# A change to a kernel

A Trainium2 kernel in Tile. Each change is traced through the code before it is run; then its result is given, and at the end why.

## The inputs

From the reference program:

~~~python
D_MODEL = 1024
BATCH = 1
SEQ = 1024
DEPTH = 1
DEC_BATCH = 1
DEC_SEQ = 2048
PAST_LEN = 128
GRID_W = 64
N_MEM = 256
HEAD_DIM = 64
N_HEADS = 8
N_KV_HEADS = 2
ATTN_W = N_HEADS * HEAD_DIM
KV_W = N_KV_HEADS * HEAD_DIM
POOL_W = 256
POOL_WINDOWS = (2, 4, 8, 16)
POOL_GROUP = POOL_W // len(POOL_WINDOWS)
N_XHEADS = 4
XATTN_W = N_XHEADS * HEAD_DIM
MIX_W = POOL_W + ATTN_W + XATTN_W
IN_W = 2 * POOL_W + 2 * ATTN_W + 2 * KV_W + 2 * XATTN_W
Q_BLOCK = 128
ROPE_THETA = 10000.0
ROPE_PAIRS = HEAD_DIM // 4
EPS = 1e-6
kernel_name = "hybrid_pool_gqa_memory_encoder"
SPLITS = [int(i) for i in np.cumsum([POOL_W, POOL_W, ATTN_W, KV_W, KV_W, ATTN_W, XATTN_W])]
_drawn_inputs = setup_inputs
def setup_inputs(seed: int = 0) -> dict:
    key = jax.random.key(seed)
    ks = jax.random.split(key, 16)
    f32 = jnp.float32
    def gain(k, shape):
        return 1.0 + 0.02 * jax.random.normal(k, shape, f32)
    return {
        "x_prompt": jax.random.normal(ks[0], (BATCH, SEQ, D_MODEL), f32),
        "x_sample": jax.random.normal(ks[1], (DEC_BATCH, DEC_SEQ, D_MODEL), f32),
        "mem_prompt": jax.random.normal(ks[2], (BATCH, N_MEM, D_MODEL), f32),
        "mem_sample": jax.random.normal(ks[3], (DEC_BATCH, N_MEM, D_MODEL), f32),
        "norm_pre": gain(ks[4], (DEPTH, D_MODEL)),
        "norm_post": gain(ks[5], (DEPTH, D_MODEL)),
        "w_in": jax.random.normal(ks[6], (DEPTH, D_MODEL, IN_W), f32) * D_MODEL ** -0.5,
        "pool_w": jax.random.normal(ks[7], (DEPTH, len(POOL_WINDOWS), POOL_GROUP, POOL_GROUP), f32) * POOL_GROUP ** -0.5,
        "pool_scale": 1.0 + 0.1 * jax.random.normal(ks[8], (DEPTH, POOL_W), f32),
        "q_norm": gain(ks[9], (DEPTH, HEAD_DIM)),
        "k_norm": gain(ks[10], (DEPTH, HEAD_DIM)),
        "mem_norm": gain(ks[11], (DEPTH, D_MODEL)),
        "w_mem_kv": jax.random.normal(ks[12], (DEPTH, D_MODEL, 2 * XATTN_W), f32) * D_MODEL ** -0.5,
        "w_out": jax.random.normal(ks[13], (DEPTH, MIX_W, D_MODEL), f32) * MIX_W ** -0.5,
    }
def setup_inputs(seed=0):
    import zlib
    import numpy as np
    out = dict(_drawn_inputs(seed))
    spreads = {}
    factors = {'norm_pre': 2.757, 'norm_post': 3.824, 'q_norm': 8.0, 'k_norm': 8.0, 'mem_norm': 8.0}
    for name, (base, spread) in spreads.items():
        noise = np.random.default_rng([zlib.crc32(name.encode()), seed]).standard_normal(out[name].shape)
        drawn = base * np.exp(spread * noise) if base else spread * noise
        out[name] = __import__('jax').numpy.asarray(drawn.astype(out[name].dtype))
    for name, factor in factors.items():
        out[name] = (out[name] * factor).astype(out[name].dtype)
    return out
~~~

## The kernel

This version passes the check below. Parts that the changes do not touch are left out, as marked.

~~~python
from contextlib import ExitStack
import concourse.bass as bass
import concourse.tile as tile
from concourse import mybir
from concourse.masks import make_identity
F32 = mybir.dt.float32
F32R = mybir.dt.float32r
AF = mybir.ActivationFunctionType
ALU = mybir.AluOpType
AX = mybir.AxisListType
PSUM = bass.MemoryType.PSUM
DRAM = bass.MemoryType.DRAM
D = 1024
NC = D // 128
EPS = 1e-6
NMEM = 256
SEQS = (("prompt", 1024), ("sample", 2048))
WINDOWS = (2, 4, 8, 16)
def encoder(ctx, tc, I, O):
    nc = tc.nc
    dram = ctx.enter_context(tc.tile_pool(name="scratch", bufs=1, space=DRAM))
    def scratch(name, shape):
        return dram.tile(shape, F32, name=name, tag=name)
    blocks = [(s, b) for s, (_, T) in enumerate(SEQS) for b in range(T // 512)]
    DQ = {}
    DQX = {}
    DG = {}
# ... lines 28 to 32 left out
        for kind in range(4):
            DG[s, b, kind] = scratch(f"dg{s}_{b}_{kind}", [128, 4, 2, 128])
    DP = [scratch(f"dp{s}", [128, 2, T]) for s, (_, T) in enumerate(SEQS)]
    DK = [scratch(f"dk{s}", [2, 3, 64, T]) for s, (_, T) in enumerate(SEQS)]
    DV = [scratch(f"dv{s}", [2, 128, T // 128, 64]) for s, (_, T) in enumerate(SEQS)]
    DKM = scratch("dkm", [2, 2, 64, 2, 2, NMEM])
    DVM = [scratch(f"dvm{s}", [128, 2, 4, 64]) for s in range(2)]
    const = ctx.enter_context(tc.tile_pool(name="const", bufs=1))
    ident = const.tile([128, 128], F32, name="ident")
    make_identity(nc, ident)
    mhalf = const.tile([128, 8], F32, name="mhalf")
    nc.vector.memset(mhalf, -0.5)
    def rsqrt(pool, ss, n, count, tag):
        r = pool.tile([128, n], F32, name="rs", tag=tag)
        nc.vector.tensor_scalar(out=r, in0=ss, scalar1=1.0 / count, scalar2=EPS,
                                op0=ALU.mult, op1=ALU.add)
        nc.gpsimd.tensor_tensor(out=r, in0=r, in1=mhalf[:, 0:n], op=ALU.pow)
        return r
    def split(hi, lo, src):
        nc.scalar.copy(out=hi, in_=src)
        nc.vector.tensor_tensor(out=lo, in0=src, in1=hi.bitcast(F32), op=ALU.subtract)
    KH, DH, DL, V = [], [], [], []
    K2, lanes32, rows64 = [], [], []
    def open_early():
        for kind in range(2):
            KH.append(early.tile([128, 2048], F32R, name=f"KH{kind}"))
        DH.append(early.tile([128, 2048], F32R, name="DH0"))
        DL.append(early.tile([128, 2048], F32R, name="DL0"))
        K2.append(early.tile([128, 2, 2, NMEM], F32R, name="K2"))
        lanes32.extend(early.tile([128, 32], F32, name=f"top{n}") for n in range(2))
        rows64.extend(early.tile([128, 512], F32R, name=f"rows{n}") for n in range(2))
        for t in lanes32:
            nc.vector.memset(t, 0.0)
        for t in rows64:
            nc.vector.memset(t.bitcast(F32), 0.0)
    has_K, has_V = set(), set()
    def load_K(s, kind, tiles, which):
        if (s, kind, which) in has_K:
            return
        has_K.add((s, kind, which))
        if kind == 2:
            nc.sync.dma_start(out=K2[0].bitcast(F32), in_=DKM[s].rearrange("j d c x m -> (j d) c x m"))
            return
        for h in range(2):
            for a in range(0, SEQS[s][1], 1024):
                nc.sync.dma_start(out=tiles[kind][64 * h:64 * h + 64, a:a + 1024].bitcast(F32),
                                  in_=DK[s][kind][which, :, a:a + 1024])
    def load_V(s, kind):
        has_V.add((s, kind))
        if kind == 2:
            nc.sync.dma_start(out=V[2], in_=DVM[s])
            return
        for a in range(0, SEQS[s][1] // 128, 8):
            nc.sync.dma_start(out=V[kind][:, a:a + 8], in_=DV[s][kind][:, a:a + 8])
    raws = {}
    def load_w_out(c):
        raws[c] = dbl.tile([128, D], F32, name="raw", tag=("y", "xr")[c % 2], bufs=1)
        nc.sync.dma_start(out=raws[c], in_=I["w_out"][0, 128 * c:128 * c + 128])
    def split_w_out(c):
        raw = raws.pop(c)
        nc.scalar.copy(out=wo_hi[:, c], in_=raw)
        nc.gpsimd.tensor_tensor(out=wo_lo[:, c], in0=raw, in1=wo_hi[:, c].bitcast(F32), op=ALU.subtract)
    def load_npost():
        nc.sync.dma_start(out=npost, in_=I["norm_post"].broadcast_to([128, D]))
    def lanes_to_rows(t, name):
        r = early.tile([128, 32], F32, name="rows32", tag=f"r{name}", bufs=2)
        nc.vector.transpose(out=r, in_=t)
        return r
    BASE = (2, 4, 6)
    class Group:
        def __init__(self, n, s, p, kind):
            self.n, self.s, self.p, self.kind = n, s, p, kind
            T = SEQS[s][1]
            self.chunks = 2 if kind == 2 else T // 128
            self.parts = 1 if kind == 2 else T // 512
            self.pieces = [(0, j) for j in range(2)] if kind == 2 else \
                [(a, lane) for a in range(self.parts) for lane in range(4)]
            self.P, self.S = {}, {}
        def load(self):
            s, p, kind = self.s, self.p, self.kind
            load_K(s, kind, KH, 0)
            self.q = early.tile([128, 2, 512], F32R, name="q", tag="q", bufs=4)
            src = DQX[s, p // 2][p % 2].rearrange("j d x c q -> (j d) x (c q)") if kind == 2 else \
                DQ[s, p, kind].rearrange("j d x t i q -> (j d) x (t i q)")
            nc.sync.dma_start(out=self.q.bitcast(F32), in_=src)
            self.top = lanes32[self.n % 2]
            self.rows = rows64[self.n % 2]
            if self.parts > 1:
                self.nb = early.tile([128, self.parts, 8], F32, name="nb", tag="nb", bufs=2)
        def load_late(self):
            s, p, kind = self.s, self.p, self.kind
            if (s, kind) not in has_V:
                load_V(s, kind)
            self.gate = dbl.tile([128, 2, 2, 128], F32, name="gate", tag="gate", bufs=4)
            g = DG[s, p // 2, 1 + kind][:, 2 * p % 4:2 * p % 4 + 2]
            if kind < 2:
                nc.sync.dma_start(out=self.gate, in_=g)
                return
            for i in range(2):
                nc.sync.dma_start(out=self.gate[:, i], in_=g[:, :, i])
        def largest(self, n):
            a, lane = self.pieces[n]
            S = psn.tile([128, 1024], F32, name="N", tag="N")
            if self.kind == 2:
                for x in range(2):
                    for j in range(2):
                        h = slice(64 * j, 64 * j + 64)
                        nc.tensor.matmul(S[:, 512 * j + 256 * x:512 * j + 256 * x + 256],
                                         lhsT=self.q[h, 0, 256 * lane + 128 * x:256 * lane + 128 * x + 128],
                                         rhs=K2[0][h, lane, 0], start=True, stop=True)
                S = S.rearrange("p (j x k) -> p j x k", j=2, x=2)
                out = self.top[:, 0:8].rearrange("p (j i x) -> p j i x", j=2, i=2)[:, :, lane]
            else:
                for j in range(2):
                    h = slice(64 * j, 64 * j + 64)
                    nc.tensor.matmul(S[:, 512 * j:512 * j + 512],
                                     lhsT=self.q[h, 0, 128 * lane:128 * lane + 128],
                                     rhs=KH[self.kind][h, 512 * a:512 * a + 512], start=True, stop=True)
                S = S.rearrange("p (j k) -> p j k", j=2)
                out = self.nb[:, a].rearrange("p (j i) -> p j i", j=2)[:, :, lane]
            nc.vector.tensor_reduce(out=out, in_=S, axis=AX.X, op=ALU.max, negate=True)
            if n == len(self.pieces) - 1:
                self.shift()
        def shift(self):
            if self.parts > 1:
                nc.vector.tensor_reduce(out=self.top[:, 0:8], in_=self.nb.rearrange("p a i -> p i a"),
                                        axis=AX.X, op=ALU.min)
                load_K(self.s, self.kind, DH, 1)
                load_K(self.s, self.kind, DL, 2)
            r = lanes_to_rows(self.top, "top")
            for j in range(2):
                row = self.rows[64 * j:64 * j + 1].rearrange("o (i b r) -> o i b r", b=4, r=32)
                for b in range(4):
                    nc.sync.dma_start(out=row[:, :, b].bitcast(F32), in_=r[32 * b + 4 * j:32 * b + 4 * j + 4])
        def weights(self, k):
            self.P[k] = dbl.tile([128, 2, 512], F32, name="P", tag="P", bufs=PBUFS)
            halves = [(slice(64 * j, 64 * j + 64), 512 * j) for j in range(2)]
            keys = slice(128 * k, 128 * k + 128)
            if k < 2:
                self.S[k] = pss.tile([128, 1024], F32, name="S", tag="S")
                for h, at in halves:
                    nc.tensor.matmul(self.S[k][:, at:at + 512], lhsT=ones_r[h], rhs=self.rows[h],
                                     start=True, stop=False, skip_group_check=True)
            S = self.S[k % 2]
            for n, (kx, qx) in enumerate(((0, 0), (0, 1), (1, 0))):
                for i in range(2 if self.kind == 2 else 1):
                    x, w = (256 * i, 256) if self.kind == 2 else (0, 512)
                    for h, at in halves:
                        K = K2[0][h, i, kx, keys] if self.kind == 2 else (DH, DL)[kx][self.kind][h, keys]
                        nc.tensor.matmul(S[:, at + x:at + x + w], lhsT=K, rhs=self.q[h, qx, x:x + w],
                                         start=False, stop=n == 2, skip_group_check=True)
            nc.scalar.activation(out=self.P[k].rearrange("p j q -> p (j q)"), in_=S, func=AF.Exp)
        def sums(self, k):
            if k == 0:
                return
            if k == 1:
                self.z = dbl.tile([128, 2, 512], F32, name="z", tag="z")
            flat = "p j q -> p (j q)"
            z, P = self.z.rearrange(flat), self.P[k].rearrange(flat)
            a = self.P[0].rearrange(flat) if k == 1 else z
            cut = CUT[self.s]
            if cut:
                nc.gpsimd.tensor_tensor(out=z[:, :cut], in0=a[:, :cut], in1=P[:, :cut], op=ALU.add)
            nc.vector.tensor_tensor(out=z[:, cut:], in0=a[:, cut:], in1=P[:, cut:], op=ALU.add)
        def values(self, ks):
            if ks[0] == 0:
                self.acc = psa.tile([128, 512], F32, name="acc", tag="acc")
            for k in ks:
                P = self.P.pop(k)
                for i in range(2 if self.kind == 2 else 1):
                    x = slice(256 * i, 256 * i + 256) if self.kind == 2 else slice(0, 512)
                    for j in range(2):
                        v = V[2][:, k, 2 * i + j] if self.kind == 2 else V[self.kind][:, k]
                        nc.tensor.matmul(self.acc[64 * j:64 * j + 64, x], lhsT=v, rhs=P[:, j, x],
                                         start=(k, i) == (0, 0), stop=k == self.chunks - 1,
                                         skip_group_check=True)
        def totals(self):
            self.zt = psa.tile([128, 512], F32, name="acc", tag="acc")
            for q in range(4):
                nc.tensor.matmul(self.zt[32 * q:32 * q + 32, 0:256], lhsT=ones,
                                 rhs=self.z[:, q // 2, 256 * (q % 2):256 * (q % 2) + 256],
                                 start=True, stop=True)
        def take(self):
            self.o = self.gate.rearrange("p i t q -> p (i t q)")
            nc.vector.tensor_tensor(out=self.o, in0=self.acc, in1=self.o, op=ALU.mult)
        def inverse(self):
            r = dbl.tile([128, 8, 32], F32, name="rz", tag="rz", bufs=1)
            nc.vector.transpose(out=r.rearrange("p b r -> p (b r)"), in_=self.zt[:, 0:256])
            one = dbl.tile([128, 8], F32, name="ro", tag="ro", bufs=1)
            nc.vector.reciprocal(out=one, in_=r[:, :, 0])
            nc.vector.tensor_copy(out=r, in_=one.unsqueeze(2).broadcast_to([128, 8, 32]))
            self.gz = dbl.tile([128, 512], F32, name="gz", tag="gz")
            back = self.gz[:, 0:256]
            nc.vector.transpose(out=back, in_=r.rearrange("p b r -> p (b r)"))
            rows = dram.tile([4, 256], F32, name="rows", tag="rows", bufs=4)
            nc.sync.dma_start(out=rows, in_=back[0:128:32])
            for j in range(2):
                src = rows[2 * j:2 * j + 2].rearrange("l q -> (l q)").unsqueeze(0)
                nc.sync.dma_start(out=self.gz[64 * j:64 * j + 64], in_=src.broadcast_to([64, 512]))
        def mix_out(self, slot, pair):
            store_mix(slot, pair, BASE[self.kind], self.o, self.gz,
                      "p (t c q) -> p c t q" if self.kind < 2 else "p (c t q) -> p c t q")
    def store_mix(slot, pair, c, a, b, v="p (c t q) -> p c t q"):
        a, b = a.rearrange(v, c=2, t=2), b.rearrange(v, c=2, t=2)
        e = nc.vector if pair.last else nc.gpsimd
        e.tensor_tensor(out=a, in0=a, in1=b, op=ALU.mult)
        def high():
            nc.scalar.copy(out=pair.parts()[0][:, c:c + 2], in_=a)
        def low():
            hi, lo = [m[:, c:c + 2] for m in pair.parts()]
            e.tensor_tensor(out=lo, in0=a, in1=hi.bitcast(F32), op=ALU.subtract)
        free = max(slot, pair.free)
        at(free + 0.4, high)
        at(free + 0.6, low)
    class Pair:
        def __init__(self, s, p):
            self.s, self.p = s, p
            self.last = (s, p) == (0, SEQS[0][1] // 256 - 1)
            self.mix = None
        def load_pool(self):
            s, p = self.s, self.p
            t = 2 * p % 4
            self.g = own.tile([128, 2, 2, 128], F32, name="pg", tag="pg")
            self.u = own.tile([128, 2, 256], F32, name="pu", tag="pu")
            for c in range(2):
                nc.sync.dma_start(out=self.g[:, c], in_=DG[s, p // 2, 0][:, t:t + 2, c])
            nc.sync.dma_start(out=self.u, in_=DP[s][:, :, 256 * p:256 * p + 256])
        def parts(self):
            if self.mix is None:
                self.mix = [own.tile([128, NC, 2, 128], F32R, name="mix", tag=f"mix{hl}") for hl in range(2)]
            return self.mix
        def pool(self, slot):
            store_mix(slot, self, 0, self.u.rearrange("p c q -> p (c q)"),
                      self.g.rearrange("p c t q -> p (c t q)"))
        def todo(self):
            tiles = [Output(self, x) for x in range(2)]
            order = (0, 1, 2, 3, 6, 7, 4, 5)
            if self.last:
                return [(o, h, c, c == order[0], c == order[-1]) for cs in (order[:6], order[6:])
                        for o in tiles for h in range(2) for c in cs]
            out = []
            for o in tiles:
                for h in range(2):
                    out += [(o, h, c, c == order[0], c == order[-1]) for c in order]
            return out
    class Output:
        def __init__(self, pair, x):
            self.pair, self.x, self.last = pair, x, pair.last
            self.s, self.t = pair.s, 2 * pair.p + x
            self.both = None
        def start(self):
            s, t = self.s, self.t
            tag = dict(tag="P", bufs=PBUFS) if self.last else dict(tag="xr", bufs=1)
            self.xr = dbl.tile([128, D], F32, name="xr", **tag)
            nc.sync.dma_start(out=self.xr, in_=I[("x_prompt", "x_sample")[s]][0, 128 * t:128 * t + 128])
            tag = dict(tag="P", bufs=PBUFS) if self.last else dict(tag="y", bufs=1)
            self.y = dbl.tile([128, D], F32, name="y", **tag)
            self.ss = dbl.tile([128, 2], F32, name="ssy", tag="ssy")
        def piece(self, h, c, first, final):
            if self.last:
                if self.both is None:
                    self.start()
                    self.both = pss.tile([128, 1024], F32, name="S", tag="S")
                ps = self.both[:, 512 * h:512 * h + 512]
            else:
                if first:
                    self.ps = pso.tile([128, 512], F32, name="py", tag="py")
                ps = self.ps
            mh, ml = [m[:, c, self.x] for m in self.pair.mix]
            cols = slice(512 * h, 512 * h + 512)
            nc.tensor.matmul(ps, lhsT=mh, rhs=wo_hi[:, c, cols], start=first, stop=False)
            nc.tensor.matmul(ps, lhsT=mh, rhs=wo_lo[:, c, cols], start=False, stop=False)
            nc.tensor.matmul(ps, lhsT=ml, rhs=wo_hi[:, c, cols], start=False, stop=final)
        def half_out(self, h):
            if not self.last:
                if h == 0:
                    self.start()
                nc.scalar.copy(out=self.y[:, 512 * h:512 * h + 512], in_=self.ps)
        def square(self, h):
            junk = own.tile([128, 512], mybir.dt.bfloat16, name="junk2", tag="junk2")
            src = self.both if self.last else self.y
            nc.scalar.activation(out=junk, in_=src[:, 512 * h:512 * h + 512], func=AF.Square,
                                 accum_out=self.ss[:, h:h + 1])
        def norm(self):
            s1 = dbl.tile([128, 1], F32, name="s1", tag="s1")
            nc.vector.tensor_tensor(out=s1, in0=self.ss[:, 0:1], in1=self.ss[:, 1:2], op=ALU.add)
            self.r = rsqrt(dbl, s1, 1, D, "rsy")
        def out(self):
            s, t, x, y = self.s, self.t, self.xr, self.y
            n = 2 if self.last else 1
            for h in range(n):
                c = slice(D // n * h, D // n * h + D // n)
                nc.vector.scalar_tensor_tensor(out=y[:, c], in0=(self.both if self.last else y)[:, c],
                                               scalar=self.r[:, 0:1], in1=npost[:, c],
                                               op0=ALU.mult, op1=ALU.mult)
                (nc.vector if h else nc.gpsimd).tensor_tensor(out=x[:, c], in0=x[:, c], in1=y[:, c], op=ALU.add)
                nc.sync.dma_start(out=O[("y_prompt", "y_sample")[s]][0, 128 * t:128 * t + 128, c],
                                  in_=x[:, c])
    CUT = (0, 512)
    HOLD = (12, 21)
    LEAD, PBUFS = 1, 5
    pairs = [Pair(s, p) for s in (1, 0) for p in range(SEQS[s][1] // 256)]
    groups = []
    for pair in pairs:
        kinds = (2, 0, 1) if pair is pairs[0] else (0, 2, 1)
        pair.groups = [Group(len(groups) + n, pair.s, pair.p, kind) for n, kind in enumerate(kinds)]
        groups += pair.groups
    turns = [(g, k) for g in groups for k in range(0, g.chunks, 2)]
    later = {}
    def at(turn, f, *args):
        later.setdefault(round(turn, 2), []).append((f, args))
    def due(turn):
        for f, args in later.pop(round(turn, 2), ()):
            f(*args)
    first = {}
    for n, (g, k) in enumerate(turns):
        first.setdefault(g, n)
    fill, until = [], [0]
    def open_fill(pair, turn):
        fill.extend(pair.todo())
        n = pairs.index(pair) + 1
        until[0] = first[pairs[n].groups[0]] + HOLD[pairs[n].s] if n < len(pairs) else turn
    for pair in pairs:
        ends = [first[g] + g.chunks // 2 - 1 for g in pair.groups]
        at(min(ends), pair.load_pool)
        pair.free = 6 if pair is pairs[0] else first[pair.groups[0]] + HOLD[pair.s]
        at(min(ends) + 2, pair.pool, min(ends) + 2)
        for g in pair.groups:
            wait = first[g] + g.chunks // 2 + 2
            at(wait + 0.6, g.mix_out, wait + 1, pair)
        at(max(max(ends) + 5, pair.free + 1), open_fill, pair, max(max(ends) + 5, pair.free + 1))
    value_runs, sums_at = {}, {}
    for g in groups:
        n, c = first[g], g.chunks // 2
        at(n + 0.2, g.load_late)
        for k in range(c):
            value_runs[n + k + 1] = g, [2 * k, 2 * k + 1]
        at(n + c + 0.6, g.take)
        sums_at[n + c + 1] = g
    for c in range(NC):
        at(2 + c, load_w_out, c)
        at(3 + c + 0.6, split_w_out, c)
    at(4 + NC, load_npost)
    looks, n = {}, len(turns)
    left = {g: list(range(len(g.pieces))) for g in groups}
    while any(left.values()):
        n -= 1
        for _ in range(2):
            able = [g for g in groups if left[g] and first[g] - LEAD > n]
            if able:
                looks.setdefault(n, []).insert(0, (able[0], left[able[0]].pop()))
    ahead = [x for n in sorted(looks) if n < 0 for x in looks[n]]
    loads = {}
    for n in looks:
        for g, k in looks[n]:
            if k == 0:
                loads.setdefault(max(n - 2, -1), []).append(g)
    def look(turn):
        if looks.get(turn):
            g, n = looks[turn].pop(0)
            g.largest(n)
    order = {mybir.EngineType.PE, mybir.EngineType.Activation, mybir.EngineType.DVE,
             mybir.EngineType.Pool}
    def look_ahead():
        if ahead:
            g, n = ahead.pop(0)
            g.largest(n)
    with ExitStack() as p1:
        one = p1.enter_context(tc.tile_pool(name="p1one", bufs=1))
        two = p1.enter_context(tc.tile_pool(name="p1two", bufs=2))
        big = p1.enter_context(tc.tile_pool(name="p1big", bufs=2))
        front = ExitStack()
        fone = front.enter_context(tc.tile_pool(name="p1fone", bufs=1, side="right"))
        ftwo = front.enter_context(tc.tile_pool(name="p1ftwo", bufs=2, side="right"))
        heads, heads2 = ExitStack(), ExitStack()
        pst = heads.enter_context(tc.tile_pool(name="pst", bufs=2, space=PSUM, side="right"))
        psz = p1.enter_context(tc.tile_pool(name="psz", bufs=4, space=PSUM))
        SB = [("mem", 0, 1, 0)] + [("tok", s, 2, 2 * i) for s, (_, T) in enumerate(SEQS)
                                   for i in range(T // 1024)]
        def rows(sb, blk, i):
            kind, s, _, b0 = SB[sb]
            if kind == "mem":
                return I[("mem_prompt", "mem_sample")[i // 2]][0, 128 * (i % 2):128 * (i % 2) + 128]
            t = 512 * (b0 + blk) + 128 * i
            return I[("x_prompt", "x_sample")[s]][0, t:t + 128]
        gains = {}
        def hT_block(sb, blk):
            kind = SB[sb][0]
            hi = big.tile([128, NC, 512], F32R, name="hT_hi", tag="hT_hi")
            lo = big.tile([128, NC, 512], F32R, name="hT_lo", tag="hT_lo")
            for i in range(4):
                x = ftwo.tile([128, D], F32, name="x", tag="x", bufs=4)
                nc.sync.dma_start(out=x, in_=rows(sb, blk, i))
                if kind not in gains:
                    gains[kind] = fone.tile([128, D], F32, name="gain", tag="gain")
                    src = I["mem_norm" if kind == "mem" else "norm_pre"]
                    nc.sync.dma_start(out=gains[kind], in_=src.broadcast_to([128, D]))
                junk = fone.tile([128, D], mybir.dt.bfloat16, name="junk", tag="junk")
                ss = ftwo.tile([128, 1], F32, name="ss", tag="ss")
                nc.scalar.activation(out=junk, in_=x, func=AF.Square, accum_out=ss)
                r = rsqrt(ftwo, ss, 1, D, "rsx")
                nc.vector.scalar_tensor_tensor(out=x, in0=x, scalar=r[:, 0:1], in1=gains[kind],
                                               op0=ALU.mult, op1=ALU.mult)
                for half in range(2):
                    pt = pst.tile([128, 4, 128], F32, name="pt", tag="pt")
                    for c in range(4):
                        cc = 4 * half + c
                        nc.tensor.transpose(out=pt[:, c], in_=x[:, 128 * cc:128 * cc + 128],
                                            identity=ident)
                    cs = slice(4 * half, 4 * half + 4)
                    split(hi[:, cs, 128 * i:128 * i + 128], lo[:, cs, 128 * i:128 * i + 128], pt)
            return hi, lo
        def weights(src, pieces, cuts=1):
            n = sum(w for _, w in pieces)
            raw = big.tile([128, NC, 384], F32, name="wraw", tag="wraw", bufs=1)
            hi = big.tile([128, NC, 384], F32R, name="w_hi", tag="w_hi")
            lo = big.tile([128, NC, 384], F32R, name="w_lo", tag="w_lo")
            for q in range(cuts):
                cs, at = slice(NC // cuts * q, NC // cuts * (q + 1)), 0
                for start, w in pieces:
                    cols = src[:, start:start + w].rearrange("(c p) f -> p c f", p=128)
                    nc.sync.dma_start(out=raw[:, cs, at:at + w], in_=cols[:, cs])
                    at += w
                split(hi[:, cs, 0:n], lo[:, cs, 0:n], raw[:, cs, 0:n])
            return hi, lo
        def product(ps, terms, beside=lambda: None):
            n = len(terms)
            for c, (sh, sl, mh, ml) in enumerate(terms):
                nc.tensor.matmul(ps, lhsT=sh, rhs=mh, start=c == 0, stop=False)
                nc.tensor.matmul(ps, lhsT=sh, rhs=ml, start=False, stop=False)
                nc.tensor.matmul(ps, lhsT=sl, rhs=mh, start=False, stop=c == n - 1)
                if c % 2:
                    beside()
        def natural(hT, w, i, col, width):
            ps = psz.tile([128, 512], F32, name="pz", tag="pz")
            tk = slice(128 * i, 128 * i + 128)
            product(ps[:, 0:width], [(hT[0][:, c, tk], hT[1][:, c, tk],
                                      w[0][:, c, col:col + width], w[1][:, c, col:col + width])
                                     for c in range(NC)])
            return ps[:, 0:width]
        def transposed(hT, w, col, *beside):
            ps = psz.tile([128, 512], F32, name="pz", tag="pz")
            f = slice(col, col + 128)
            product(ps, [(w[0][:, c, f], w[1][:, c, f], hT[0][:, c], hT[1][:, c]) for c in range(NC)], *beside)
            return ps
        NTT = SEQS[1][1] // 128
        def rope_tables():
            out = []
            raw = [ftwo.tile([128, NTT, 64], F32, name="ropec", tag="ropec", bufs=1),
                   ftwo.tile([128, NTT, 64], F32, name="ropes", tag="ropes", bufs=1)]
            for r, key in zip(raw, ("rope_c", "rope_s")):
                nc.sync.dma_start(out=r, in_=I[key])
            for key in ("k_norm", "q_norm"):
                g = fone.tile([128, 2, 64], F32, name="hg", tag="hg" + key)
# ... lines 487 to 495 left out
                for j in range(2):
                    if key == "q_norm":
                        t = raw[j]
                    else:
                        t = fone.tile([128, NTT, 64], F32, name="ropek", tag=f"ropek{j}")
# ... lines 501 to 506 left out
        def norm_rope(ps, parts, tt):
            n = sum(h for h, _ in parts)
            w = 64 * n
            z = ftwo.tile([128, 384], F32, name="z", tag="z")
            sq = ftwo.tile([128, 384], F32, name="sq", tag="sq")
            t1 = ftwo.tile([128, 384], F32, name="t1", tag="t1")
            nc.scalar.copy(out=z[:, 0:w], in_=ps[:, 0:w])
            nc.scalar.activation(out=sq[:, 0:w], in_=ps[:, 0:w], func=AF.Square)
            ss = ftwo.tile([128, 6], F32, name="ssh", tag="ssh")
# ... lines 516 to 540 left out
        steps = [fone.tile([128, 128], F32, name=f"kprev{n}") for n in range(2)]
        def heads_transposed(src, npair, keys=None):
            pt = pst.tile([128, 4, 128], F32, name="ptq", tag="ptq")
            for c in range(npair):
                nc.tensor.transpose(out=pt[:, c], in_=src[:, 128 * c:128 * c + 128], identity=ident)
            o = ftwo.tile([128, 2, 3, 128], F32R, name="qst", tag="qst")
            split(o[:, 0, 0:npair], o[:, 1, 0:npair], pt[:, 0:npair])
            if keys is not None:
                old = steps[keys % 2]
                d = pt[:, 1]
                if keys > 1:
                    d = ftwo.tile([128, 128], F32, name="kstep", tag="kstep")
# ... lines 553 to 556 left out
        def store_heads(o, c, dst, j):
            nc.sync.dma_start(out=dst, in_=o[64 * j:64 * j + 64, :, c].bitcast(F32))
        def group_n0(s, b, hT, w):
            for i in range(4):
                tt = 4 * b + i
                ps = natural(hT, w, i, 0, 384)
                o = heads_transposed(norm_rope(ps, [(6, rope["q"])], tt), 3)
                for j in range(2):
                    nc.sync.dma_start(
                        out=DQ[s, tt // 2, 0][j, :, :, tt % 2],
                        in_=o[64 * j:64 * j + 64, :, 0:2].bitcast(F32))
                    store_heads(o, 2, DQ[s, tt // 2, 1][j, :, :, tt % 2, 0], j)
        def group_n1(s, b, hT, w):
            if not rope:
                rope.update(zip("qk", rope_tables()))
            for i in range(4):
                tt = 4 * b + i
                ps = natural(hT, w, i, 0, 384)
                vst = ftwo.tile([128, 2, 64], F32, name="vst", tag="vst")
# ... lines 576 to 583 left out
        poolw = one.tile([128, 2, 128], F32, name="poolw")
        pscale = one.tile([128, 2], F32, name="pscale")
        invw = one.tile([128, 2], F32, name="invw")
        edge = one.tile([128, 2, 16], F32, name="edge")
        def pool_constants():
            nc.vector.memset(poolw, 0.0)
            nc.sync.dma_start(out=edge, in_=I["pool_edge"])
            for g in range(4):
                p = slice(64 * (g % 2), 64 * (g % 2) + 64)
                nc.sync.dma_start(out=poolw[p, g // 2, 64 * (g % 2):64 * (g % 2) + 64],
                                  in_=I["pool_w"][0, g])
                nc.vector.memset(invw[p, g // 2:g // 2 + 1], 1.0 / WINDOWS[g])
            nc.sync.dma_start(out=pscale, in_=I["pool_scale"][0].rearrange("(c p) -> p c", p=128))
        pool_state = {}
        def pool_chunk(s, b, c, ps):
            if not pool_state:
                pool_constants()
            T = SEQS[s][1]
            first, last = b == 0, 512 * (b + 1) == T
            L = 512 + 32
            u = two.tile([128, L], F32, name="u", tag=f"u{c}")
# ... lines 605 to 613 left out
            s2 = one.tile([128, L], F32, name="s2", tag="s2")
            s4 = one.tile([128, L], F32, name="s4", tag="s4")
            sm = one.tile([128, L], F32, name="sm", tag="sm")
            def add(out, a, sh, lo, hi, rows_):
                nc.gpsimd.tensor_tensor(out=out[rows_, lo:hi], in0=a[rows_, lo - sh[0]:hi - sh[0]],
                                        in1=a[rows_, lo + sh[1]:hi + sh[1]], op=ALU.add)
# ... lines 620 to 641 left out
            while at < hi:
                n = min(512, hi - at)
                pm = pst.tile([128, 512], F32, name="pm", tag="ptq")
# ... lines 645 to 651 left out
        def gate_chunk(s, b, kind, c, ps):
            g = big.tile([128, 512], F32, name="gst", tag="gst")
            nc.scalar.activation(out=g, in_=ps, func=AF.Silu)
            nc.sync.dma_start(out=DG[s, b, kind][:, :, c],
                              in_=g.rearrange("p (i t) -> p i t", t=128))
        def qx_chunk(s, b, c, ps):
            o = big.tile([128, 2, 512], F32R, name="qxst", tag="qxst", bufs=1)
            split(o[:, 0], o[:, 1], ps)
            for j in range(2):
                for hl in range(2):
                    nc.sync.dma_start(
                        out=DQX[s, b][:, j, :, hl, c].rearrange("p d q -> d p q"),
                        in_=o[64 * j:64 * j + 64, hl].rearrange("d (p q) -> d p q", p=2).bitcast(F32))
        CH = [(0, pool_chunk, (0,)), (128, pool_chunk, (1,)),
# ... lines 666 to 669 left out
        def chunks_group(chunks):
            def run(s, b, hT, w, *beside):
                for k, (_, f, args) in enumerate(chunks):
                    f(s, b, *args, transposed(hT, w, 128 * k, *beside))
            pieces = []
            for col, _, _ in chunks:
                if pieces and pieces[-1][0] + pieces[-1][1] == col:
                    pieces[-1] = (pieces[-1][0], pieces[-1][1] + 128)
                else:
                    pieces.append((col, 128))
            return pieces, run
        w_in = I["w_in"][0]
        w_mem = I["w_mem_kv"][0]
# ... lines 683 to 685 left out
        def mem_k(s, b, hT, w):
            for c in range(2):
                ps = transposed(hT, w, 128 * c)
                o = big.tile([128, 2, 512], F32R, name="qxst", tag="qxst", bufs=1)
                nc.vector.tensor_scalar(out=ps, in0=ps, scalar1=0.125, scalar2=None, op0=ALU.mult)
                split(o[:, 0], o[:, 1], ps)
                for j in range(2):
                    for hl in range(2):
                        nc.sync.dma_start(
                            out=DKM[:, j, :, c, hl].rearrange("s d m -> d s m"),
                            in_=o[64 * j:64 * j + 64, hl].rearrange("d (s m) -> d s m", s=2).bitcast(F32))
        def mem_v(s, b, hT, w):
            for i in range(4):
                ps = natural(hT, w, i, 0, 256).rearrange("p (h d) -> p h d", d=64)
                vst = ftwo.tile([128, 4, 64], F32, name="vmst", tag="vmst", bufs=1)
                nc.scalar.copy(out=vst, in_=ps)
                nc.sync.dma_start(out=DVM[i // 2][:, i % 2], in_=vst)
        mem_groups = [(w_mem, [(256, 256)], mem_v), (w_mem, [(0, 256)], mem_k)]
        def groups_of(sb):
            return mem_groups if SB[sb][0] == "mem" else tok_groups
        def first_weights(sb):
            src, pieces, _ = groups_of(sb)[0]
            return weights(src, pieces, cuts=2 if sb == 0 else 1)
        cur = [hT_block(0, 0)]
        nxt_w = first_weights(0)
        rope = {}
        early = psn = None
        for sb, (kind, s, nb, b0) in enumerate(SB):
            groups = groups_of(sb)
            nxt = []
            for gi, (src, pieces, run) in enumerate(groups):
                w = nxt_w
                if gi + 1 < len(groups):
                    nxt_w = weights(groups[gi + 1][0], groups[gi + 1][1])
                elif sb + 1 < len(SB):
                    nxt_w = first_weights(sb + 1)
                final = gi + 1 == len(groups)
                last = sb + 1 == len(SB)
                if last and gi == 3:
                    front.close()
                    early = ctx.enter_context(tc.tile_pool(name="early", bufs=1, side="right", reuse_waits="tile"))
                    open_early()
                    for g in loads.pop(-1):
                        g.load()
                if last and gi == 3:
                    heads.close()
                    psn = heads2.enter_context(tc.tile_pool(name="psn", bufs=2, space=PSUM, side="right", reuse_waits="tile"))
                for blk in range(nb):
                    if kind == "mem" and gi == 0 and blk == 0:
                        nxt.append(hT_block(sb + 1, 0))
                    if last and final:
                        with tc.manual_schedule(engines={mybir.EngineType.PE}):
                            run(s, b0 + blk, cur[blk], w, look_ahead)
                    else:
                        run(s, b0 + blk, cur[blk], w)
                    if final and sb + 1 < len(SB) and len(nxt) < SB[sb + 1][2]:
                        nxt.append(hT_block(sb + 1, len(nxt)))
            cur = nxt
    heads2.close()
    def pool(name, bufs, space=bass.MemoryType.SB):
        return ctx.enter_context(tc.tile_pool(name=name, bufs=bufs, space=space, reuse_waits="tile"))
    own = pool("p2one", 1)
    dbl = pool("p2two", 2)
    psn = pool("psn2", 1, PSUM)
    pss = pool("pss", 2, PSUM)
    psa = pool("psa", 1, PSUM)
    pso = pool("pso", 1, PSUM)
    ones = own.tile([128, 32], F32, name="ones")
    nc.vector.memset(ones, 1.0)
    ones_r = own.tile([128, 128], F32R, name="ones_r")
    nc.vector.memset(ones_r.bitcast(F32), 1.0)
    DH.append(own.tile([128, 2048], F32R, name="DH1"))
    DL.append(own.tile([128, 2048], F32R, name="DL1"))
    V += [own.tile([128, 16, 64], F32, name=f"V{kind}") for kind in range(2)]
    V.append(own.tile([128, 2, 4, 64], F32, name="V2"))
    wo_hi = own.tile([128, NC, D], F32R, name="wo_hi")
    wo_lo = own.tile([128, NC, D], F32R, name="wo_lo")
    npost = own.tile([128, D], F32, name="npost")
    def project(turn):
        n = -(-len(fill) // max(1, until[0] - turn)) if fill else 0
        for _ in range(n):
            out, h, c, start, final = fill.pop(0)
            out.piece(h, c, start, final)
            if final:
                if h == 0 and not out.last:
                    for m in sorted(later):
                        for x in [x for x in later[m] if x[0].__name__ in ("square", "norm", "out")]:
                            later[m].remove(x)
                            x[0](*x[1])
                out.half_out(h)
                at(turn + 0.6, out.square, h)
                if h == 1:
                    at(turn + 1, out.norm)
                    at(turn + 1.6, out.out)
                yield
        yield
    with tc.manual_schedule(engines=order):
        turn = 0
        while turn < len(turns) or later or fill:
            g, k = turns[turn] if turn < len(turns) else (None, 0)
            before, kb = turns[turn - 1] if 0 < turn <= len(turns) else (None, 0)
            for x in loads.get(turn, ()):
                x.load()
            due(turn)
            look(turn)
            if before:
                before.sums(kb + 1)
            due(turn + 0.2)
            if g:
                g.weights(k)
                g.weights(k + 1)
            look(turn)
            if turn in sums_at:
                sums_at[turn].totals()
                sums_at[turn].inverse()
            if g:
                g.sums(k)
            due(turn + 0.4)
            pieces = project(turn)
            if turn in sums_at or (fill and until[0] > turn):
                next(pieces)
            if turn in value_runs:
                h, ks = value_runs[turn]
                h.values(ks)
            for _ in pieces:
                pass
            due(turn + 0.6)
            turn += 1
_INS = ("x_prompt", "x_sample", "mem_prompt", "mem_sample", "norm_pre", "norm_post", "w_in", "pool_w",
        "pool_scale", "q_norm", "k_norm", "mem_norm", "w_mem_kv", "w_out")
def _shape_constants():
    import numpy as np
    T = SEQS[1][1]
    freqs = np.power(np.float32(10000.0), -np.arange(16, dtype=np.float32) / np.float32(16))
    t = np.arange(T)
    row = (t // 64).astype(np.float32)[:, None] * freqs
    col = (t % 64).astype(np.float32)[:, None] * freqs
    c = np.concatenate([np.cos(row), np.cos(row), np.cos(col), np.cos(col)], axis=1)
    s = np.concatenate([-np.sin(row), np.sin(row), -np.sin(col), np.sin(col)], axis=1)
    edge = np.ones((128, 2, 16), np.float32)
    for g, w in enumerate(WINDOWS):
        p = slice(64 * (g % 2), 64 * (g % 2) + 64)
        for i in range(8):
            edge[p, g // 2, i] = w / (i + w - w // 2 - max(0, i - w // 2))
            e = i - 8
            edge[p, g // 2, 8 + i] = w / (min(0, e + w - w // 2) - (e - w // 2))
    c, s = [np.ascontiguousarray(x.astype(np.float32).reshape(T // 128, 128, 64).transpose(1, 0, 2))
            for x in (c, s)]
    return {"rope_c": c, "rope_s": s, "pool_edge": edge}
def kernel(**inputs):
    import numpy as np
# ... lines 837 to 841 left out
    I = {n: nc.dram_tensor(n, a.shape, mybir.dt.from_np(a.dtype), kind="ExternalInput").ap()
         for n, a in arrays.items()}
    O = {"y_" + n: nc.dram_tensor("y_" + n, (1, T, D), F32, kind="ExternalOutput").ap() for n, T in SEQS}
    with tile.TileContext(nc, schedule_with_timeline_sim=True) as tc, ExitStack() as ctx:
        encoder(ctx, tc, I, O)
    r = run_bass_kernel_spmd(nc, [arrays], core_ids=[0])
    return tuple(r.results[0]["y_" + n] for n, _ in SEQS)
~~~

## The check

Each version is built for the chip and then run in the instruction-level simulator with its race detector on. The run must end, and the outputs must be finite and agree with the reference within bounds. A version can fail by a data race, a semaphore race, a deadlock, NaN or inf, wrong values, a read of memory that it has not written, or a refusal by the build. The simulator fills memory that was never written with NaN and refuses most reads of bytes that still belong to an earlier tile. Tile gives a tile its slot at its first write; tiles of one tag take their slots in the order in which the code first writes them, while other ready work may be reordered; a deadlock over slots is found when the kernel is built. The race detector takes semaphore waits and drains, with what follows from them, as order. Queue order serves between TensorE's matmuls and transposes, except in the row-tile case below; on another engine it does not order a compute instruction's write after an earlier compute instruction's read, whatever the distance. It also counts as data races, when nothing orders them, two engines on one PSUM bank and 32-partition quadrant, reads included; two matmuls from different row tiles of one tiling mode into one bank and quadrant; and two Pool instructions in which different Q7 cores both read or both write the same 16 partitions, the cores being counted from each operand's start partition. A wait on an engine's compute instruction covers its earlier compute instructions. Most reads of SBUF or PSUM bytes last written under another tensor's name are refused, padding included.

## Change 1, to the kernel above

~~~diff
--- before.py
+++ after.py
@@ -198,7 +198,7 @@
             if ks[0] == 0:
                 self.acc = psa.tile([128, 512], F32, name="acc", tag="acc")
             for k in ks:
-                P = self.P.pop(k)
+                P = self.P[k]
                 for i in range(2 if self.kind == 2 else 1):
                     x = slice(256 * i, 256 * i + 256) if self.kind == 2 else slice(0, 512)
                     for j in range(2):
@@ -207,7 +207,8 @@
                                          start=(k, i) == (0, 0), stop=k == self.chunks - 1,
                                          skip_group_check=True)
         def totals(self):
-            self.zt = psa.tile([128, 512], F32, name="acc", tag="acc")
+            self.zt = pso.tile([128, 512], F32, name="py", tag="py") if self.kind == 2 else \
+                psa.tile([128, 512], F32, name="acc", tag="acc")
             for q in range(4):
                 nc.tensor.matmul(self.zt[32 * q:32 * q + 32, 0:256], lhsT=ones,
                                  rhs=self.z[:, q // 2, 256 * (q % 2):256 * (q % 2) + 256],
@@ -215,9 +216,11 @@
         def take(self):
             self.o = self.gate.rearrange("p i t q -> p (i t q)")
             nc.vector.tensor_tensor(out=self.o, in0=self.acc, in1=self.o, op=ALU.mult)
+        def turned(self):
+            self.r = dbl.tile([128, 8, 32], F32, name="rz", tag="rz", bufs=1)
+            nc.vector.transpose(out=self.r.rearrange("p b r -> p (b r)"), in_=self.zt[:, 0:256])
         def inverse(self):
-            r = dbl.tile([128, 8, 32], F32, name="rz", tag="rz", bufs=1)
-            nc.vector.transpose(out=r.rearrange("p b r -> p (b r)"), in_=self.zt[:, 0:256])
+            r = self.r
             one = dbl.tile([128, 8], F32, name="ro", tag="ro", bufs=1)
             nc.vector.reciprocal(out=one, in_=r[:, :, 0])
             nc.vector.tensor_copy(out=r, in_=one.unsqueeze(2).broadcast_to([128, 8, 32]))
@@ -242,8 +245,8 @@
             hi, lo = [m[:, c:c + 2] for m in pair.parts()]
             e.tensor_tensor(out=lo, in0=a, in1=hi.bitcast(F32), op=ALU.subtract)
         free = max(slot, pair.free)
-        at(free + 0.4, high)
-        at(free + 0.6, low)
+        at(free + 0.6, high)
+        at(free + 1, low)
     class Pair:
         def __init__(self, s, p):
             self.s, self.p = s, p
@@ -258,7 +261,9 @@
                 nc.sync.dma_start(out=self.g[:, c], in_=DG[s, p // 2, 0][:, t:t + 2, c])
             nc.sync.dma_start(out=self.u, in_=DP[s][:, :, 256 * p:256 * p + 256])
         def parts(self):
-            if self.mix is None:
+            if self.mix is None and self.last:
+                self.mix = [K[0].rearrange("p (c x q) -> p c x q", c=NC, x=2) for K in (DH, DL)]
+            elif self.mix is None:
                 self.mix = [own.tile([128, NC, 2, 128], F32R, name="mix", tag=f"mix{hl}") for hl in range(2)]
             return self.mix
         def pool(self, slot):
@@ -317,19 +322,18 @@
             s1 = dbl.tile([128, 1], F32, name="s1", tag="s1")
             nc.vector.tensor_tensor(out=s1, in0=self.ss[:, 0:1], in1=self.ss[:, 1:2], op=ALU.add)
             self.r = rsqrt(dbl, s1, 1, D, "rsy")
-        def out(self):
+        def out(self, h):
             s, t, x, y = self.s, self.t, self.xr, self.y
-            n = 2 if self.last else 1
-            for h in range(n):
-                c = slice(D // n * h, D // n * h + D // n)
-                nc.vector.scalar_tensor_tensor(out=y[:, c], in0=(self.both if self.last else y)[:, c],
-                                               scalar=self.r[:, 0:1], in1=npost[:, c],
-                                               op0=ALU.mult, op1=ALU.mult)
-                (nc.vector if h else nc.gpsimd).tensor_tensor(out=x[:, c], in0=x[:, c], in1=y[:, c], op=ALU.add)
-                nc.sync.dma_start(out=O[("y_prompt", "y_sample")[s]][0, 128 * t:128 * t + 128, c],
-                                  in_=x[:, c])
+            c = slice(512 * h, 512 * h + 512)
+            nc.vector.scalar_tensor_tensor(out=y[:, c], in0=(self.both if self.last else y)[:, c],
+                                           scalar=self.r[:, 0:1], in1=npost[:, c],
+                                           op0=ALU.mult, op1=ALU.mult)
+            e = nc.vector if h and self.last else nc.gpsimd
+            e.tensor_tensor(out=x[:, c], in0=x[:, c], in1=y[:, c], op=ALU.add)
+            nc.sync.dma_start(out=O[("y_prompt", "y_sample")[s]][0, 128 * t:128 * t + 128, c],
+                              in_=x[:, c])
     CUT = (0, 512)
-    HOLD = (12, 21)
+    HOLD, PIECES = (13, 21), (8, 4)
     LEAD, PBUFS = 1, 5
     pairs = [Pair(s, p) for s in (1, 0) for p in range(SEQS[s][1] // 256)]
     groups = []
@@ -347,32 +351,33 @@
     first = {}
     for n, (g, k) in enumerate(turns):
         first.setdefault(g, n)
-    fill, until = [], [0]
-    def open_fill(pair, turn):
+    fill = []
+    def open_fill(pair):
         fill.extend(pair.todo())
-        n = pairs.index(pair) + 1
-        until[0] = first[pairs[n].groups[0]] + HOLD[pairs[n].s] if n < len(pairs) else turn
     for pair in pairs:
         ends = [first[g] + g.chunks // 2 - 1 for g in pair.groups]
         at(min(ends), pair.load_pool)
-        pair.free = 6 if pair is pairs[0] else first[pair.groups[0]] + HOLD[pair.s]
+        pair.free = first[pair.groups[0]] + (6 if pair.last else HOLD[pair.s])
         at(min(ends) + 2, pair.pool, min(ends) + 2)
         for g in pair.groups:
             wait = first[g] + g.chunks // 2 + 2
             at(wait + 0.6, g.mix_out, wait + 1, pair)
-        at(max(max(ends) + 5, pair.free + 1), open_fill, pair, max(max(ends) + 5, pair.free + 1))
+        at(max(ends) + (3 if pair.last else 7), open_fill, pair)
     value_runs, sums_at = {}, {}
     for g in groups:
         n, c = first[g], g.chunks // 2
         at(n + 0.2, g.load_late)
-        for k in range(c):
-            value_runs[n + k + 1] = g, [2 * k, 2 * k + 1]
-        at(n + c + 0.6, g.take)
-        sums_at[n + c + 1] = g
+        for k in range(0, c, 2):
+            value_runs[n + k + 1] = g, list(range(2 * k, min(2 * k + 4, 2 * c)))
+        end = max(n + c, n + 2)
+        at(end + 0.1, g.take)
+        sums_at[n + c] = g
+        at(n + c + 1.1, g.turned)
+        at(n + c + 1.4, g.inverse)
     for c in range(NC):
-        at(2 + c, load_w_out, c)
-        at(3 + c + 0.6, split_w_out, c)
-    at(4 + NC, load_npost)
+        at(2 + 2 * c, load_w_out, c)
+        at(3 + 2 * c + 0.4, split_w_out, c)
+    at(4 + 2 * NC, load_npost)
     looks, n = {}, len(turns)
     left = {g: list(range(len(g.pieces))) for g in groups}
     while any(left.values()):
@@ -386,7 +391,7 @@
     for n in looks:
         for g, k in looks[n]:
             if k == 0:
-                loads.setdefault(max(n - 2, -1), []).append(g)
+                loads.setdefault(max(n - 3, -1), []).append(g)
     def look(turn):
         if looks.get(turn):
             g, n = looks[turn].pop(0)
@@ -762,8 +767,9 @@
     wo_lo = own.tile([128, NC, D], F32R, name="wo_lo")
     npost = own.tile([128, D], F32, name="npost")
     def project(turn):
-        n = -(-len(fill) // max(1, until[0] - turn)) if fill else 0
-        for _ in range(n):
+        if turn in value_runs or not fill:
+            return
+        for _ in range(PIECES[turns[turn][0].s] if turn < len(turns) else 8):
             out, h, c, start, final = fill.pop(0)
             out.piece(h, c, start, final)
             if final:
@@ -775,10 +781,10 @@
                 out.half_out(h)
                 at(turn + 0.6, out.square, h)
                 if h == 1:
-                    at(turn + 1, out.norm)
-                    at(turn + 1.6, out.out)
-                yield
-        yield
+                    at(turn + 1.2, out.norm)
+                    at(turn + 1.4, out.out, 0)
+                    at(turn + 2.4, out.out, 1)
+                break
     with tc.manual_schedule(engines=order):
         turn = 0
         while turn < len(turns) or later or fill:
@@ -788,6 +794,7 @@
                 x.load()
             due(turn)
             look(turn)
+            due(turn + 0.1)
             if before:
                 before.sums(kb + 1)
             due(turn + 0.2)
@@ -795,20 +802,15 @@
                 g.weights(k)
                 g.weights(k + 1)
             look(turn)
-            if turn in sums_at:
-                sums_at[turn].totals()
-                sums_at[turn].inverse()
             if g:
                 g.sums(k)
             due(turn + 0.4)
-            pieces = project(turn)
-            if turn in sums_at or (fill and until[0] > turn):
-                next(pieces)
+            project(turn)
             if turn in value_runs:
                 h, ks = value_runs[turn]
                 h.values(ks)
-            for _ in pieces:
-                pass
+            if turn in sums_at:
+                sums_at[turn].totals()
             due(turn + 0.6)
             turn += 1
 _INS = ("x_prompt", "x_sample", "mem_prompt", "mem_sample", "norm_pre", "norm_post", "w_in", "pool_w",
~~~

### Trace

1. Hunks, in order.
- `values`: `self.P[k]` is no longer popped (tag `P`, 5 slots).
- `totals`: the kind-2 `zt` moves to `pso`, tag `py` (1 slot).
- `turned` is split from `inverse` (tag `rz`, 1 slot).
- `store_mix`: `high` moves to `free+0.6`, `low` to `free+1` (tags `mix`, `gate`, `pu`).
- `parts`: the last pair's mix reuses `DH[0]` and `DL[0]`.
- `out(h)`: one 512-column half per call.
- `HOLD=(13,21)`, `PIECES=(8,4)`; new `pair.free` and `open_fill` turns.
- `value_runs` takes 4 chunks; `take`, `sums_at`, `turned`, `inverse` are retimed (tag `acc`).
- The `w_out` loads and `load_npost` are spread out; group loads move to `n-3` (tag `q`, `KH`, `K2`).
- `project` and the main loop are reordered; `due(turn+0.1)` is added.

2. Turn numbers. An s=1 pair takes 8+1+8=17 turns, so pairs 0–7 start at 0, 17, …, 119. An s=0 pair takes 4+1+4=9 turns, so pairs 8–11 start at 136, 145, 154, 163. `len(turns)` is 172.
Pair 1: kind 0 at 17–24, kind 2 at 25, kind 1 at 26–33. Pair 8: 136–139, 140, 141–144.

3. Value runs and `P`. Pair 1 has runs at 18, 20, 22, 24 (kind 0), 26 (kind 2), 27, 29, 31, 33 (kind 1), so no key collides. The run at n+k+1 reads chunks 2k to 2k+3, and `g.weights(k+1)` wrote chunk 2k+3 earlier in that same turn. At turn 26 kind 2's P0, P1 and kind 1's P0, P1 are live, which is 4 of 5 slots. At 27 the finished kind-2 run has freed two slots before P2 and P3 are written.

4. The `acc` slot. For kind 0 of pair 1 the last values are at 24, `take` at 25.1, `totals` at the end of 25 (after `before.sums(15)`), `turned` at 26.1, and kind 2's `acc` at the end of 26. Kind 2's `take` is at `max(26,27)+0.1`=27.1, and kind 1's `acc` follows at the end of 27. Each reader is written before the next writer. On `rz`: `turned` 26.1, `inverse` 26.4, `turned` 27.1, `inverse` 27.4. `turned` is a VectorE read of fp32 PSUM with one PSUM input, which is legal.

5. Does kind 2's `zt` take `py` in the middle of an output half? Pair 0's fill opens at 16+7=23. The turns outside `value_runs` are 23, 25, 28, 30, 32, 34, 36, 38, with 4 pieces each. The first half runs at 23 and 25, and `half_out` copies it at 25. `totals` takes `py` at 26, `turned` reads it at 27.1, and the next half starts at 28. Pair 1 repeats this at 40, 42, 43. In s=0 a half fits in one turn: pair 7's pieces run at 143, 145, 147, 149, and the kind-2 totals fall at 141 and 150. The slot is free each time.

6. The `mix` tags. Pair 1 has `free`=38 and `high` at 38.6, after pair 0's final pieces in `project(38)`; `low` is at 39 and the fill at 40. Pair 8 has `free`=149 and `high` at 149.6, after pair 7's last pieces at 149. For `gate` (4 slots), pair 1's three gates are held to 39, the fourth arrives at 34.2 and the fifth at 42.2, which fits.

7. The `pu` slot. `self.u = own.tile(..., tag="pu")` comes from `own = pool("p2one", 1)`, so there is one slot. The last reader of `u` is `low`: `e.tensor_tensor(out=lo, in0=a, ...)`, with `e = nc.gpsimd` for every pair but the last. The next pair's `pool` calls `store_mix`, whose first line `e.tensor_tensor(out=a, in0=a, in1=b, op=ALU.mult)` also runs on GpSimd and reads the new `u`.
- Pair 0 to 1: `low` at 22, `load_pool` at 24, `pool` at 26. The order is sound, and stays so through pair 7.
- Pair 7 to 8: pair 7's `pool` runs at 126+2=128, `free`=max(128,119+21)=140, so `low` is queued at 141. Pair 8 has `min(ends)`=139, so `load_pool` is at 139 and `at(min(ends) + 2, pair.pool, ...)` is at 141.

Which comes first within `later[141]`? `at` appends. Pair 8's `pool` was appended in the set-up loop, and pair 7's `low` only at turn 128. `due(141)` therefore emits pair 8's multiply first and pair 7's `low` after it. Before the change `low` sat at 140.6, ahead of 141.

8. Following that order. `tc.manual_schedule(engines=order)` lists `EngineType.Pool`, so the written order stands on GpSimd. Pair 8's multiply waits for the DMA `out=self.u`. That DMA is the first write of the new tile and needs the only `pu` slot. The slot is released after pair 7's `low`, which stands behind the multiply on the same engine. The three wait on one another. Pair 8 to 9 has the same shape: `free`=136+13=149, `low` at 150, and pair 9's `pool` at 148+2=150. A deadlock over slots is found when the kernel is built.

9. Last pair's mix. `DH[0]` is [128, 2048] F32R, and 8×2×128=2048 matches the view. Kind 0's last `weights` is at 166; `free`=169, so the first `high` is at 169.6. All eight chunks are written under the same tile name before they are read. Kind 1's `mix_out` is at 174.6, `high` at 175.6 and `low` at 176. The fill opens at 174 and spends 174–176 on the 24 pieces of `order[:6]`, so chunks 4 and 5 are first read at 177. `xr` and `y` of the two outputs use 4 of the 5 `P` slots.

10. Output steps. `norm` at +1.2 and `out` at +1.4 and +2.4 have keys that `due` visits. The flush under `h == 0 and not out.last` emits pending `out` calls before `start()` retakes `xr` and `y`. The last `split_w_out` is at 17.4 and `load_npost` at 20, both ahead of the fill at 23.

11. Loads at `n-3`. With kind 1 starting at f, the loads fall at f−21 (kind 0), f−13 (kind 1), f−6 (kind 2) and, except after pair 7, f−4 (next kind 0). At f−4 four `q` tiles are live, equal to `bufs=4`. Pair 8's `K2` load is at 135, after pair 7's kind-2 `weights` at 127. Its `KH[0]` and `KH[1]` loads at 128 and 132 follow pair 7's last looks at 126 or earlier.

12. Some lines of `hT_block`, `largest`, `pool_chunk` and others are left out; none of them decides steps 7 and 8.

13. Weighing. The `py`, `acc`, `P`, `mix` and `q` suspicions close on turn numbers. The `pu` cycle at turn 141, repeated at 150, follows from the append order in `later` and the fixed GpSimd order, so it holds on every schedule and is met at build time, before any value is computed. The forecast is a deadlock over the `pu` slot.

Verdict before the run: it deadlocks (chance of passing: 6 in 100).

### Result

The version deadlocked.

~~~text
DeadlockException: Deadlock detected!
Tile pu_12987 (needed by I-12990, InstDMACopy from kernel.py::262) is waiting for a slot of tag 'pu' (without tag= or offset=, a tile's tag is its name) of pool 'p2one' (bufs=1); all of that tag's slots are held by pu_12331.
Tile gate_13055 (needed by I-13056, InstDMACopy from kernel.py::132) is waiting for a slot of tag 'gate' (without tag= or offset=, a tile's tag is its name) of pool 'p2two' (bufs=4); all of that tag's slots are held by gate_11994, gate_12385, gate_12457, gate_12815.
Tile pg_13534 (needed by I-13536, InstDMACopy from kernel.py::261) is waiting for a slot of tag 'pg' (without tag= or offset=, a tile's tag is its name) of pool 'p2one' (bufs=1); all of that tag's slots are held by pg_12986.
Tile q_13400 (needed by I-13401, InstDMACopy from kernel.py::117) is waiting for a slot of tag 'q' (without tag= or offset=, a tile's tag is its name) of pool 'early' (bufs=4); all of that tag's slots are held by q_12619, q_12867, q_13110, q_13297.
Tile xr_13526 (needed by I-13527, InstDMACopy from kernel.py::292) is waiting for a slot of tag 'xr' (without tag= or offset=, a tile's tag is its name) of pool 'p2two' (bufs=1); all of that tag's slots are held by xr_13289.
Tile acc_13217 (needed by I-13218, InstMatmult from kernel.py::206) is waiting for a slot of tag 'acc' (without tag= or offset=, a tile's tag is its name) of pool 'psa' (bufs=1); all of that tag's slots are held by acc_13164.
If the tiles on a line above must be live at the same time, raise bufs= for their tag or give some of them another tag.
  line 847, in kernel: with tile.TileContext(nc, schedule_with_timeline_sim=True) as tc, ExitStack() as ctx:
~~~

## Trying a fix

Steps 7 and 8 found it: `pu_12987` is pair 8's `u`, and `pu_12331` is pair 7's. The same tie at 150 recurs at 159 and, with VectorE multiplying, harmlessly at 168. Queueing every `pool` at the already visited 0.1 puts each `low` first and keeps its timing.

~~~diff
--- before.py
+++ after.py
@@ -359,5 +359,5 @@
         at(min(ends), pair.load_pool)
         pair.free = first[pair.groups[0]] + (6 if pair.last else HOLD[pair.s])
-        at(min(ends) + 2, pair.pool, min(ends) + 2)
+        at(min(ends) + 2.1, pair.pool, min(ends) + 2)
         for g in pair.groups:
             wait = first[g] + g.chunks // 2 + 2
~~~

At 141, 150 and 159 GpSimd now gets `low` before the multiply that needs its slot. The slot argument stays whole, so `high` and `low` keep their turns. The fifth `gate` waits for the lows at 141, while its `take` comes at 142.1; `q` peaks at four. No tile is added. The remaining risk is a race or a slot cycle after turn 141, which the first failure would have hidden. Chance of passing: 85 in 100.

The patched version passed the check.

The run confirms that moving `pool` to 0.1 cures the fault for the check; the patched version was not run on a chip. `low` keeps its turn. Pair 8's load into `pu` still waits for pair 7's `low` at 141. On GpSimd the multiply stands behind that `low` and the three other `low` calls that pair 7 queued for 141, and it still waits there for the DMA. The claim that 168 was harmless was not run alone.

## Why change 1 failed

A tile keeps its slot until its last use, and on an engine in written order that use must stand ahead of anything that waits for the next tile of a one-slot tag. The rule comes from the code and the message. Before the change `low` at `free + 0.6` (140.6 for pair 7) came ahead of `pool` at 141.

On a chip. The build stops while the instructions are being ordered, so no program exists and nothing reaches a chip.

The trace in hindsight. Steps 7 and 8 decided it, and their numbers recount correctly. The result bears out step 8's assumption that `manual_schedule` keeps the written order on GpSimd.

Step 9 is false in "spends 174–176 on the 24 pieces" and "first read at 177". Pair 10's fill opens at 169 and takes turns 170, 172, 173 and 174, so those pieces run at 175–177 and chunks 4 and 5 are first read at 178, still after `low` at 176.

Step 6 counted `gate` for pair 1 only. At 140.2 a fifth gate meets four held ones, three of them until 141. The patched version leaves `load_late` as it was and passes, so the `gate` wait does not deadlock by itself.

Step 11 is false in giving f−21 and f−13 for every pair: they hold for pairs 1–7. In s=0 kind 0 and kind 1 load at f−13 and f−9, as that step's own 128 and 132 for pair 8 show; `q` still peaks at four.

Step 12 is false in naming `hT_block` and `largest`: both are printed whole.

To carry over. When a change retimes the last reader of a one-slot tile, or what waits for the next tile of that tag, in a manually ordered schedule, compute the reader's turn against whatever on the same engine waits for that next tile, directly or through another engine. Do so for every pair and above all where the pair length changes. Resolve ties by the order in which the calls were appended.
